# Tail of the expert loop: one more block combined on chip instead of scattered to DRAM, with new homes for the kept rows and final sums split into opened and closed PSUM groups

A Trainium2 kernel in Tile, reviewed for correctness before it was run.

## The reference

~~~python
import math
import jax, jax.numpy as jnp
from jax import lax
import numpy as np
D_MODEL = 1024
BATCH = 1
SEQ = 512
DEPTH = 1
MEM_LEN = 256
CHUNK = 128
A_GROUPS = 8
A_WIDTH = D_MODEL
A_GROUP_DIM = A_WIDTH // A_GROUPS
SB_HEADS = 8
SB_HEAD_DIM = D_MODEL // SB_HEADS
SB_WIDTH = SB_HEADS * SB_HEAD_DIM
Q_BLOCK = 128
MEM_HEADS = 4
MEM_HEAD_DIM = 128
MEM_WIDTH = MEM_HEADS * MEM_HEAD_DIM
N_EXPERTS = 64
TOP_K = 8
N_GROUPS = 8
TOPK_GROUPS = 4
EXPERT_HIDDEN = 256
SHARED_HIDDEN = 256
ROUTED_SCALE = 2.5
MOE_BLOCK = 256
LN_EPS = 1e-5
ALPHA = (2 * DEPTH) ** 0.25
BETA = (8 * DEPTH) ** -0.25
IN_WIDTH = 2 * A_WIDTH + 3 * SB_WIDTH + 2 * D_MODEL
kernel_name = "hybrid_gmlp_stickbreak_mem_moe_deepnorm"
def layer_norm(x, g, b):
    xf = x.astype(jnp.float32)
    mu = jnp.mean(xf, axis=-1, keepdims=True)
    var = jnp.mean(jnp.square(xf - mu), axis=-1, keepdims=True)
    y = (xf - mu) * lax.rsqrt(var + LN_EPS) * g.astype(jnp.float32) + b.astype(jnp.float32)
    return y.astype(x.dtype)
def chunk_gmlp(u, v, ln_g, ln_b, w_s, b_s):
    bsz, seq, _ = u.shape
    n_chunks = seq // CHUNK
    v = layer_norm(v, ln_g, ln_b).reshape(bsz, n_chunks, CHUNK, A_GROUPS, A_GROUP_DIM)
    w = jnp.tril(w_s)
    mixed = jnp.einsum('gts,bcsgd->bctgd', w, v) + b_s.T[None, None, :, :, None]
    return u * mixed.reshape(bsz, seq, A_WIDTH)
def stick_breaking_attention(q, k, v):
    seq = q.shape[1]
    scale = SB_HEAD_DIM ** -0.5
    outs = []
    for i in range(seq // Q_BLOCK):
        q0 = i * Q_BLOCK
        kend = q0 + Q_BLOCK
        qb = q[:, q0:kend]
        kb = k[:, :kend]
        vb = v[:, :kend]
        z = jnp.einsum('bqhd,bkhd->bhqk', qb, kb,
                       preferred_element_type=jnp.float32) * scale
        t_pos = q0 + jnp.arange(Q_BLOCK)
        s_pos = jnp.arange(kend)
        mask = s_pos[None, :] < t_pos[:, None]
        log_stay = jnp.where(mask, jax.nn.log_sigmoid(-z), 0.0)
        log_w = jax.nn.log_sigmoid(z) + lax.cumsum(log_stay, axis=3, reverse=True) - log_stay
        a = jnp.where(mask, jnp.exp(log_w), 0.0)
        outs.append(jnp.einsum('bhqk,bkhd->bqhd', a.astype(v.dtype), vb))
    return jnp.concatenate(outs, axis=1)
def memory_attention(x, mem, w_q, w_kv, w_o):
    bsz, seq, _ = x.shape
    q = (x @ w_q).reshape(bsz, seq, MEM_HEADS, MEM_HEAD_DIM)
    k, v = jnp.split(mem @ w_kv, 2, axis=-1)
    k = k.reshape(bsz, MEM_LEN, MEM_HEADS, MEM_HEAD_DIM)
    v = v.reshape(bsz, MEM_LEN, MEM_HEADS, MEM_HEAD_DIM)
    logits = jnp.einsum('bqhd,bmhd->bhqm', q, k,
                        preferred_element_type=jnp.float32) * (MEM_HEAD_DIM ** -0.5)
    p = jax.nn.softmax(logits, axis=-1).astype(v.dtype)
    o = jnp.einsum('bhqm,bmhd->bqhd', p, v).reshape(bsz, seq, MEM_WIDTH)
    return o @ w_o
def swiglu(x, w_gate, w_up, w_down):
    return (jax.nn.silu(x @ w_gate) * (x @ w_up)) @ w_down
def route(xf, w_router, e_bias):
    n_tok = xf.shape[0]
    scores = jax.nn.sigmoid(xf.astype(jnp.float32) @ w_router.astype(jnp.float32))
    sel = scores + e_bias.astype(jnp.float32)[None, :]
    grouped = sel.reshape(n_tok, N_GROUPS, N_EXPERTS // N_GROUPS)
    group_score = jnp.sum(lax.top_k(grouped, 2)[0], axis=-1)
    _, gidx = lax.top_k(group_score, TOPK_GROUPS)
    gmask = jnp.any(gidx[:, :, None] == jnp.arange(N_GROUPS)[None, None, :], axis=1)
    emask = jnp.repeat(gmask, N_EXPERTS // N_GROUPS, axis=1)
    sel = jnp.where(emask, sel, -jnp.inf)
    _, idx = lax.top_k(sel, TOP_K)
    w = jnp.take_along_axis(scores, idx, axis=1)
    w = w / jnp.sum(w, axis=-1, keepdims=True) * ROUTED_SCALE
    return idx, w
def routed_experts(xf, idx, gate_w, w_gate, w_up, w_down):
    n_tok, d = xf.shape
    n_assign = n_tok * TOP_K
    flat_e = idx.reshape(-1).astype(jnp.int32)
    flat_tok = jnp.repeat(jnp.arange(n_tok, dtype=jnp.int32), TOP_K)
    flat_w = gate_w.reshape(-1)
    order = jnp.argsort(flat_e)
    e_sorted = flat_e[order]
    tok_sorted = flat_tok[order]
    w_sorted = flat_w[order]
    counts = jnp.bincount(flat_e, length=N_EXPERTS).astype(jnp.int32)
    start = jnp.cumsum(counts) - counts
    padded = (counts + MOE_BLOCK - 1) // MOE_BLOCK * MOE_BLOCK
    pad_end = jnp.cumsum(padded)
    pad_start = pad_end - padded
    dest = pad_start[e_sorted] + (jnp.arange(n_assign, dtype=jnp.int32) - start[e_sorted])
    n_blocks = -(-n_assign // MOE_BLOCK) + N_EXPERTS
    n_rows = n_blocks * MOE_BLOCK
    row_tok = jnp.full((n_rows,), n_tok, jnp.int32).at[dest].set(tok_sorted)
    row_w = jnp.zeros((n_rows,), xf.dtype).at[dest].set(w_sorted.astype(xf.dtype))
    block_start = jnp.arange(n_blocks, dtype=jnp.int32) * MOE_BLOCK
    block_e = jnp.minimum(jnp.searchsorted(pad_end, block_start, side='right'),
                          N_EXPERTS - 1).astype(jnp.int32)
    x_pad = jnp.concatenate([xf, jnp.zeros((1, d), xf.dtype)], axis=0)
    def block_fn(args):
        toks, e = args
        xb = x_pad[toks]
        return swiglu(xb, w_gate[e], w_up[e], w_down[e])
    yb = lax.map(block_fn, (row_tok.reshape(n_blocks, MOE_BLOCK), block_e))
    y = yb.reshape(n_rows, d) * row_w[:, None]
    return jax.ops.segment_sum(y, row_tok, num_segments=n_tok + 1)[:n_tok]
def setup_inputs(seed: int = 0) -> dict:
    key = jax.random.key(seed)
    ks = jax.random.split(key, 32)
    f32 = jnp.float32
    def nrm(k, shape, scale):
        return jax.random.normal(k, shape, f32) * scale
    return {
        "x": nrm(ks[0], (BATCH, SEQ, D_MODEL), 1.0),
        "mem": nrm(ks[1], (BATCH, MEM_LEN, D_MODEL), 1.0),
        "ln_in_g": 1.0 + nrm(ks[2], (D_MODEL,), 0.02),
        "ln_in_b": nrm(ks[3], (D_MODEL,), 0.02),
        "w_in": nrm(ks[4], (DEPTH, D_MODEL, IN_WIDTH), D_MODEL ** -0.5),
        "b_in": nrm(ks[5], (DEPTH, IN_WIDTH), 0.02),
        "ln_v_g": 1.0 + nrm(ks[6], (DEPTH, A_WIDTH), 0.02),
        "ln_v_b": nrm(ks[7], (DEPTH, A_WIDTH), 0.02),
        "w_spatial": nrm(ks[8], (DEPTH, A_GROUPS, CHUNK, CHUNK), CHUNK ** -0.5),
        "b_spatial": 1.0 + nrm(ks[9], (DEPTH, A_GROUPS, CHUNK), 0.02),
        "w_out": nrm(ks[10], (DEPTH, D_MODEL, D_MODEL), BETA * D_MODEL ** -0.5),
        "ln1_g": 1.0 + nrm(ks[11], (DEPTH, D_MODEL), 0.02),
        "ln1_b": nrm(ks[12], (DEPTH, D_MODEL), 0.02),
        "w_mem_q": nrm(ks[13], (DEPTH, D_MODEL, MEM_WIDTH), D_MODEL ** -0.5),
        "w_mem_kv": nrm(ks[14], (DEPTH, D_MODEL, 2 * MEM_WIDTH), D_MODEL ** -0.5),
        "w_mem_o": nrm(ks[15], (DEPTH, MEM_WIDTH, D_MODEL), BETA * MEM_WIDTH ** -0.5),
        "ln2_g": 1.0 + nrm(ks[16], (DEPTH, D_MODEL), 0.02),
        "ln2_b": nrm(ks[17], (DEPTH, D_MODEL), 0.02),
        "w_router": nrm(ks[18], (DEPTH, D_MODEL, N_EXPERTS), D_MODEL ** -0.5),
        "router_bias": nrm(ks[19], (DEPTH, N_EXPERTS), 0.01),
        "w_exp_gate": nrm(ks[20], (DEPTH, N_EXPERTS, D_MODEL, EXPERT_HIDDEN), D_MODEL ** -0.5),
        "w_exp_up": nrm(ks[21], (DEPTH, N_EXPERTS, D_MODEL, EXPERT_HIDDEN), D_MODEL ** -0.5),
        "w_exp_down": nrm(ks[22], (DEPTH, N_EXPERTS, EXPERT_HIDDEN, D_MODEL), BETA * EXPERT_HIDDEN ** -0.5),
        "w_sh_gate": nrm(ks[23], (DEPTH, D_MODEL, SHARED_HIDDEN), D_MODEL ** -0.5),
        "w_sh_up": nrm(ks[24], (DEPTH, D_MODEL, SHARED_HIDDEN), D_MODEL ** -0.5),
        "w_sh_down": nrm(ks[25], (DEPTH, SHARED_HIDDEN, D_MODEL), BETA * SHARED_HIDDEN ** -0.5),
        "ln3_g": 1.0 + nrm(ks[26], (DEPTH, D_MODEL), 0.02),
        "ln3_b": nrm(ks[27], (DEPTH, D_MODEL), 0.02),
    }
def reference(x, mem, ln_in_g, ln_in_b, w_in, b_in, ln_v_g, ln_v_b, w_spatial, b_spatial,
              w_out, ln1_g, ln1_b, w_mem_q, w_mem_kv, w_mem_o, ln2_g, ln2_b,
              w_router, router_bias, w_exp_gate, w_exp_up, w_exp_down,
              w_sh_gate, w_sh_up, w_sh_down, ln3_g, ln3_b):
    bsz, seq, d = x.shape
    split_at = [A_WIDTH, 2 * A_WIDTH,
                2 * A_WIDTH + SB_WIDTH,
                2 * A_WIDTH + 2 * SB_WIDTH,
                2 * A_WIDTH + 3 * SB_WIDTH,
                2 * A_WIDTH + 3 * SB_WIDTH + D_MODEL]
    x = layer_norm(x, ln_in_g, ln_in_b)
    for l in range(DEPTH):
        proj = x @ w_in[l] + b_in[l]
        u_a, v_a, q_b, k_b, v_b, g_a, g_b = jnp.split(proj, split_at, axis=-1)
        y_a = chunk_gmlp(jax.nn.gelu(u_a, approximate=False), jax.nn.gelu(v_a, approximate=False),
                         ln_v_g[l], ln_v_b[l], w_spatial[l], b_spatial[l])
        heads = (bsz, seq, SB_HEADS, SB_HEAD_DIM)
        y_b = stick_breaking_attention(q_b.reshape(heads), k_b.reshape(heads),
                                       v_b.reshape(heads)).reshape(bsz, seq, SB_WIDTH)
        merged = jax.nn.sigmoid(g_a) * y_a + jax.nn.sigmoid(g_b) * y_b
        x = layer_norm(ALPHA * x + merged @ w_out[l], ln1_g[l], ln1_b[l])
        m = memory_attention(x, mem, w_mem_q[l], w_mem_kv[l], w_mem_o[l])
        x = layer_norm(ALPHA * x + m, ln2_g[l], ln2_b[l])
        xf = x.reshape(bsz * seq, d)
        idx, gate_w = route(xf, w_router[l], router_bias[l])
        moe = swiglu(xf, w_sh_gate[l], w_sh_up[l], w_sh_down[l]) + \
            routed_experts(xf, idx, gate_w, w_exp_gate[l], w_exp_up[l], w_exp_down[l])
        x = layer_norm(ALPHA * x + moe.reshape(bsz, seq, d), ln3_g[l], ln3_b[l])
    return x
_drawn_inputs = setup_inputs
def setup_inputs(seed=0):
    import zlib
    import numpy as np
    out = dict(_drawn_inputs(seed))
    spreads = {}
    factors = {'ln_v_g': 3.783, 'ln_v_b': 4.184, 'b_spatial': 4.178, 'ln3_g': 2.801, 'ln3_b': 3.118}
    for name, (base, spread) in spreads.items():
        noise = np.random.default_rng([zlib.crc32(name.encode()), seed]).standard_normal(out[name].shape)
        drawn = base * np.exp(spread * noise) if base else spread * noise
        out[name] = __import__('jax').numpy.asarray(drawn.astype(out[name].dtype))
    for name, factor in factors.items():
        out[name] = (out[name] * factor).astype(out[name].dtype)
    return out
~~~

## The kernel before

This version passed the check below.

Parts that the change does not touch are left out, as marked.

~~~python
from contextlib import ExitStack
from itertools import chain
import concourse.bass as bass
import concourse.tile as tile
from concourse import mybir
from concourse.masks import make_identity
from concourse._compat import with_exitstack
FT = mybir.dt.float32
FR = mybir.dt.float32r
BF = mybir.dt.bfloat16
I32 = mybir.dt.int32
AF = mybir.ActivationFunctionType
OP = mybir.AluOpType
PSUM = bass.MemoryType.PSUM
DRAM = bass.MemoryType.DRAM
T = 512
D = 1024
KC = 8
NCH = 4
H = 8
MH = 4
ML = 256
NE = 64
EH = 256
ALPHA = 2.0 ** 0.25
EPS = 1e-5
SCALE = 128.0 ** -0.5
NEG = -1e30
RA, RP, RX = 3, 7, 10
XT = ("x01", "x23", "t01")
@with_exitstack
def decoder_layer(ctx: ExitStack, tc: tile.TileContext, I, out, dbg=None):
    nc = tc.nc
    dbg = dbg or {}
    cp = ctx.enter_context(tc.tile_pool(name="cp", bufs=1, reuse_waits="tile"))
    wq = ctx.enter_context(tc.tile_pool(name="wq", bufs=4, reuse_waits="tile"))
    pp = ctx.enter_context(tc.tile_pool(name="pp", bufs=1, space=PSUM))
    dp = ctx.enter_context(tc.tile_pool(name="dp", bufs=1, space=DRAM))
    sm = ctx.enter_context(tc.tile_pool(name="sm", bufs=4, reuse_waits="tile"))
    wr = ctx.enter_context(tc.tile_pool(name="wr", bufs=1, reuse_waits="tile"))
    ring = Ring(wr, 4)
    xx = ctx.enter_context(tc.tile_pool(name="xx", bufs=1, reuse_waits="tile"))
    xl = ctx.enter_context(tc.tile_pool(name="xl", bufs=1, reuse_waits="tile"))
    xp_ctx = ctx.enter_context(ExitStack())
    xp = xp_ctx.enter_context(tc.tile_pool(name="xp", bufs=1, reuse_waits="tile"))
    x2d = dp.tile([T, D], FT, name="x2d")
    accs = [dp.tile([T, D], FT, name="acc%d" % i) for i in range(2)]
    x2dv = x2d.rearrange("(c t) d -> t c d", t=128)
    accv = [a.rearrange("(c t) d -> t c d", t=128) for a in accs]
    def row_pair(name, tag):
        t = xx.tile([128, 2, D], FT, name=name, tag=tag)
        return [t[:, i] for i in range(2)]
    def accps(i=None):
        return pp.tile([128, 512], FT, name="acc", tag="a", bufs=4)
    def trps():
        return pp.tile([128, 512], FT, name="trp", tag="b", bufs=2)
    def zps():
        return pp.tile([128, 512], FT, name="zp", tag="c", bufs=2)
    idf = cp.tile([128, 128], FT, name="idf")
    make_identity(nc, idf)
    mhalf = cp.tile([128, 80], FT, name="mhalf")[:, 0:1]
    nc.vector.memset(mhalf, -0.5)
    def bcast(src, n):
        return bass.AP(tensor=src.tensor, offset=src.offset, ap=[[0, 128], [1, n]])
    def split(hi, lo, src):
        return nc.scalar.copy(hi, src), nc.vector.tensor_sub(lo, src, hi.bitcast(FT))
    def mm3(ps, s, m, start, stop):
# ... lines 68 to 70 left out
    def wpieces(view, K, N):
# ... lines 72 to 74 left out
        for k0 in range(0, K, per):
            raw.append(ring.tile([128, per, N]))
            nc.sync.dma_start(raw[-1], view[:, k0:k0 + per])
        for k0, r in zip(range(0, K, per), raw):
            for k1 in range(0, per, kk):
                hi = wq.tile([128, kk, N], FR, name="whi", tag="h")
                lo = wq.tile([128, kk, N], FR, name="wlo", tag="l")
# ... lines 82 to 91 left out
    def centred(dst, src, g):
        st = sm.tile([128, 2, 6], FT, name="st", tag="st")
        for j in range(2):
            nc.vector.bn_stats(st[:, j], src[:, j * 512:(j + 1) * 512])
        mv = sm.tile([128, 2], FT, name="mv", tag="mv")
        nc.vector.bn_aggr(mv, st)
        rs = sm.tile([128, 1], FT, name="rs", tag="rs")
# ... lines 99 to 105 left out
    xTh = xp.tile([128, KC, T], FR, name="xTh", tag="xTh")
    xTl = xl.tile([128, KC, T], FR, name="xTl", tag="xTl")
    X = row_pair("X01", "x01") + row_pair("X23", "x23")
    def residual(c, n0, ps, sums, scale=ALPHA):
        sl = X[c][:, n0:n0 + 512]
        nc.vector.scalar_tensor_tensor(sl, sl, scale, ps, op0=OP.mult, op1=OP.add,
                                       accum_out=sums[:, c, n0 // 512:n0 // 512 + 1])
    def norm_in(c, gb, junk):
        nm = sm.tile([128, 1], FT, name="nm", tag="nm")
# ... lines 115 to 117 left out
    def residual_norm(c, sums, gb, junk):
        nm = sm.tile([128, 1], FT, name="nm", tag="nm")
        nc.vector.tensor_scalar(nm, sums[:, c, 0:1], sums[:, c, 1:2], -1.0 / D, op0=OP.add, op1=OP.mult)
        return norm_tail(c, nm, gb, junk)
    def norm_tail(c, nm, gb, junk):
        sq = sm.tile([128, 1], FT, name="sq", tag="sq")
# ... lines 124 to 132 left out
    def xm(k):
        return xTh[:, k], xTl[:, k]
    def transpose_split(hi, lo, src, c):
        sv = src.rearrange("t (p k) -> t k p", k=KC)
        for k0 in range(0, KC, 4):
# ... lines 138 to 140 left out
            sl = (slice(None), slice(k0, k0 + 4), slice(c * 128, (c + 1) * 128))
            last = split(hi[sl], lo[sl], ps)
        return last
    Kf = xx.tile([128, MH, ML], FT, name="Kf", tag="t2")
    Vf = xx.tile([128, 2, 512], FT, name="Vf", tag="t3")
    xv = I["x"][0].rearrange("(c t) d -> t c d", t=128)
    with tc.tile_pool(name="pk", bufs=1, reuse_waits="tile") as pk:
        mth = pk.tile([128, KC, ML], FR, name="mth")
        mtl = pk.tile([128, KC, ML], FR, name="mtl")
        mts = []
        w_kv = I["w_mem_kv"][0].rearrange("(p k) n -> p k n", k=KC)
        for c in range(2):
            mt = pk.tile([128, D], FT, name="mt", tag="mt", bufs=2)
            nc.sync.dma_start(mt, I["mem"][0, c * 128:(c + 1) * 128])
            mts.append(mt)
        for c in range(2):
            on_act, on_dve = transpose_split(mth, mtl, mts[c], c)
# ... lines 158 to 163 left out
        junk = pk.tile([128, D], FT, name="junk")
        brow = pk.tile([56, 128], FT, name="brow")
        acc = [accps() for _ in range(MH)]
        for k, w in chain([w0], wk):
            if k == 4:
# ... lines 169 to 174 left out
        bps = zps()
        nc.tensor.transpose(bps[:, 0:56], brow, idf[0:56, 0:56])
        bcol = cp.tile([128, 56], FT, name="bcol")
        nc.vector.tensor_copy(bcol, bps[:, 0:56])
        for c in range(NCH):
            norm_in(c, gb, junk)
            transpose_split(xTh, xTl, X[c], c)
        acc = [accps() for _ in range(2)]
        for k, w in wpieces(w_kv[:, :, 512:1024], KC, 512):
            for c in range(2):
# ... lines 185 to 189 left out
    def proj_tok(view, N, evac):
        acc = [accps() for _ in range(NCH)]
        for k, w in wpieces(view, KC, N):
            for c in range(NCH):
# ... lines 194 to 196 left out
    def proj_feat(view, N, evac):
        nb = N // 128
        acc = [accps() for _ in range(nb)]
        for k, w in wpieces(view, KC, N):
            for j in range(nb):
# ... lines 202 to 205 left out
    nmask = cp.tile([128, 128], FT, name="nmask")
# ... lines 207 to 209 left out
    ones = cp.tile([128, 1], FT, name="ones")
    nc.vector.memset(ones, 1.0)
    yp_ctx = ctx.enter_context(ExitStack())
    yq = yp_ctx.enter_context(tc.tile_pool(name="yq", bufs=1, reuse_waits="tile"))
    Y = [yq.tile([128, T], FT, name="Y%d" % h, tag="y%d" % h) for h in range(H)]
    with tc.tile_pool(name="pb", bufs=1, reuse_waits="tile") as pb:
        ATh = pb.tile([128, NCH, T], FR, name="ATh")
        ATl = pb.tile([128, NCH, T], FR, name="ATl")
        nc.vector.memset(ATh[:, 3, 256:384].bitcast(FT), 0.0)
        nc.vector.memset(ATl[:, 3, 256:384].bitcast(FT), 0.0)
        def fm_split(tag, base, dst):
            def evac(j, ps):
                hi = pb.tile([128, T], FR, name=tag + "h", tag=tag + "h", bufs=2)
                lo = pb.tile([128, T], FR, name=tag + "l", tag=tag + "l", bufs=2)
                b = bcol[:, base + j:base + j + 1]
                nc.scalar.activation(hi, ps, AF.Identity, bias=b)
                nc.vector.scalar_tensor_tensor(lo, ps, b, hi.bitcast(FT), op0=OP.add, op1=OP.subtract)
                dst.append((hi, lo))
            return evac
        def attend(h, q, k, v):
            for i in range(NCH):
# ... lines 231 to 233 left out
                zp = zps()
                mm3(zp[:, 0:nn], (q[0][:, tq], q[1][:, tq]), (k[0][:, 0:nn], k[1][:, 0:nn]), True, True)
                nc.vector.tensor_tensor(zp[:, tq], zp[:, tq], nmask, op=OP.add)
                be = pb.tile([128, T], FT, name="be", tag="be", bufs=2)
                sy = pb.tile([128, T + 1], FT, name="sy", tag="sy", bufs=1)
                qq = pb.tile([128, T], FT, name="qq", tag="qq", bufs=1)
# ... lines 240 to 246 left out
                for j in range(i + 1):
                    nc.tensor.transpose(ps[:, j], be[:, j * 128:(j + 1) * 128], idf)
                split(ATh[:, 0:i + 1, tq], ATl[:, 0:i + 1, tq], ps[:, 0:i + 1])
            yp = zps()
# ... lines 251 to 255 left out
        for hp in range(H // 2):
# ... lines 257 to 260 left out
            vh = pb.tile([128, NCH, 256], FR, name="vh", tag="vh")
            vl = pb.tile([128, NCH, 256], FR, name="vl", tag="vl")
            bvb = pb.tile([128, 256], FT, name="bvb", tag="bvb", bufs=2)
# ... lines 264 to 276 left out
    up = up_ctx.enter_context(tc.tile_pool(name="up", bufs=1, reuse_waits="tile"))
    U = [up.tile([128, T], FT, name="U%d" % h, tag="u%d" % h) for h in range(H)]
    with tc.tile_pool(name="pa", bufs=1, reuse_waits="tile") as pa:
        V = pa.tile([128, NCH, D], FT, name="V")
        bva = pa.tile([128, D], FT, name="bva")
        nc.scalar.dma_start(bva, bcast(I["b_in"][0, D:2 * D], D))
        bsp = pa.tile([128, H, 128], FT, name="bsp")
        nc.scalar.dma_start(bsp.rearrange("p g t -> p (g t)"), bcast(I["b_spatial"][0], D))
        wsp = pa.tile([128, H, 128], FT, name="wsp")
        nc.scalar.dma_start(wsp, I["w_spatial"][0].rearrange("g t s -> t g s"))
        gbv = ln_load(I["ln_v_g"], I["ln_v_b"])
        def v_block(n0):
            def evac(c, ps):
                sl = V[:, c, n0:n0 + 512]
                nc.vector.tensor_tensor(sl, ps, bva[:, n0:n0 + 512], op=OP.add)
                nc.scalar.activation(sl, sl, AF.Gelu)
            proj_tok(w_in[:, :, D + n0:D + n0 + 512], 512, evac)
        def u_block(n0):
            def evac(j, ps):
                h = n0 // 128 + j
                nc.scalar.activation(U[h], ps, AF.Gelu, bias=bcol[:, h:h + 1])
            proj_feat(w_in[:, :, n0:n0 + 512], 512, evac)
        v_block(0)
        v_block(512)
        wT = pa.tile([128, H, 128], FT, name="wT")
# ... lines 302 to 304 left out
        for g0 in range(0, H, 4):
            ps = trps().rearrange("p (k t) -> p k t", k=4)
            for g in range(4):
                nc.tensor.transpose(ps[:, g], wsp[:, g0 + g], idf)
            nc.vector.tensor_copy(wT[:, g0:g0 + 4], ps)
        for c in range(NCH):
# ... lines 311 to 313 left out
        for g in range(H):
            ps = zps().rearrange("p (c t) -> p c t", c=NCH)
            for c in range(NCH):
                nc.tensor.matmul(ps[:, c], V[:, c, g * 128:(g + 1) * 128], wT[:, g],
                                 start=True, stop=True)
            tm = pa.tile([128, NCH, 128], FT, name="tm", tag="tm", bufs=2)
            nc.vector.tensor_tensor(tm, ps, bsp[:, g][:, None, :].to_broadcast([128, NCH, 128]), op=OP.add)
            uv = U[g].rearrange("p (c t) -> p c t", c=NCH)
            nc.vector.tensor_tensor(uv, uv, tm, op=OP.mult)
    w2x = ctx.enter_context(tc.tile_pool(name="w2x", bufs=1, side="right", reuse_waits="tile"))
    kv_ctx = ctx.enter_context(ExitStack())
    kvp = kv_ctx.enter_context(tc.tile_pool(name="kvp", bufs=1, side="right", reuse_waits="tile"))
    KTh = kvp.tile([128, MH, ML], FR, name="KTh")
    KTl = kvp.tile([128, MH, ML], FR, name="KTl")
    Vl = kvp.tile([128, 2, 512], FR, name="Vl")
    with tc.tile_pool(name="pm", bufs=1, reuse_waits="tile") as pm:
        gb1 = ln_load(I["ln1_g"], I["ln1_b"])
        M = []
        def ga_block(n0):
            def evac(j, ps):
                h = n0 // 128 + j
                sg = pm.tile([128, T], FT, name="sg", tag="sg", bufs=2)
                nc.scalar.activation(sg, ps, AF.Sigmoid, bias=bcol[:, 40 + h:41 + h])
                nc.vector.tensor_tensor(sg, sg, U[h], op=OP.mult)
                nc.vector.tensor_tensor(sg, sg, Y[h], op=OP.add)
                M.append((up.tile([128, T], FR, name="Mh%d" % h, tag="u%d" % h),
                          yq.tile([128, T], FR, name="Ml%d" % h, tag="y%d" % h)))
                split(*M[h], sg)
                if "mT" in dbg:
                    nc.sync.dma_start(dbg["mT"][h * 128:(h + 1) * 128], sg)
            proj_feat(w_in[:, :, 5 * D + n0:5 * D + n0 + 512], 512, evac)
        ga_block(0)
        ga_block(512)
        split(KTh, KTl, Kf)
        Vh = xx.tile([128, 2, 512], FR, name="Vh", tag="t2")
        split(Vh, Vl, Vf)
        w_out = I["w_out"][0].rearrange("(k p) n -> p k n", p=128)
        sums = pm.tile([128, NCH, 2], FT, name="sums")
        junk = pm.tile([128, D], BF, name="junk")
        acc = [accps() for _ in range(NCH)]
        for k, w in wpieces(w_out[:, :, 0:512], KC, 512):
            for c in range(NCH):
                cs = slice(c * 128, (c + 1) * 128)
                mm3(acc[c], (M[k][0][:, cs], M[k][1][:, cs]), w, k == 0, k == KC - 1)
        for c in range(NCH):
            residual(c, 0, acc[c], sums)
        wo = resident(w_out[:, :, 512:1024], KC, 512)
        for c in range(NCH):
            cs = slice(c * 128, (c + 1) * 128)
            ps = accps()
            for k in range(KC):
                mm3(ps, (M[k][0][:, cs], M[k][1][:, cs]), wo[k], k == 0, k == KC - 1)
            residual(c, 512, ps, sums)
            residual_norm(c, sums, gb1, junk)
            transpose_split(xTh, xTl, X[c], c)
    up_ctx.close()
    yp_ctx.close()
    if "x1" in dbg:
        [nc.sync.dma_start(dbg["x1"][c * 128:(c + 1) * 128], X[c]) for c in range(NCH)]
    ring.add(w2x, 2)
    rp_ctx = ctx.enter_context(ExitStack())
    rt = rp_ctx.enter_context(tc.tile_pool(name="rt", bufs=1, reuse_waits="tile"))
    iota1 = cp.tile([128, 128], FT, name="iota1")
    for a in range(2):
        nc.gpsimd.iota(iota1[:, 64 * a:64 * a + 64].rearrange("p (x b y) -> p x b y", x=2, b=8),
                       pattern=[[64, 2], [1, 8], [16, 4]], base=1 + 8 * a, channel_multiplier=0,
                       allow_small_or_imprecise_dtypes=True)
    posm = cp.tile([128, NCH, NE], FT, name="posm")
    PL = 5
    pay = cp.tile([128, NCH, NE, PL], BF, name="pay")
    cnt = cp.tile([128, NE], FT, name="cnt")
    wroh = rt.tile([128, KC, NE], FR, name="wroh")
    wrol = rt.tile([128, KC, NE], FR, name="wrol")
    rb = rt.tile([128, NE], FT, name="rb")
    nc.scalar.dma_start(rb, bcast(I["router_bias"], NE))
    before = rt.tile([128, 128], BF, name="before")
# ... lines 390 to 392 left out
    onesb = rt.tile([128, 128], BF, name="onesb")
    nc.vector.memset(onesb, 1.0)
    nc.gpsimd.iota(pay[:, :, :, 0], pattern=[[0, NCH], [0, NE]], base=0, channel_multiplier=1,
                   allow_small_or_imprecise_dtypes=True)
    nc.gpsimd.iota(pay[:, :, :, 1], pattern=[[128, NCH], [0, NE]], base=-1024, channel_multiplier=0,
                   allow_small_or_imprecise_dtypes=True)
    Mb = rt.tile([128, NCH, NE], BF, name="Mb")
    W = rt.tile([128, NCH, NE], FT, name="W")
    G12 = rt.tile([128, NCH, 12], FT, name="G12")
    nc.vector.memset(G12, NEG)
    g8 = rt.tile([128, NCH, 8], FT, name="g8")
    def scores(c0):
# ... lines 405 to 408 left out
        lTs = rt.tile([NE, 256], FT, name="lTs")
        nc.scalar.copy(lTs, lT)
        lg = zps()[:, 0:2 * NE].rearrange("p (c e) -> p c e", c=2)
        for i in range(2):
            nc.tensor.transpose(lg[:, i], lTs[:, i * 128:(i + 1) * 128], idf[0:NE, 0:NE])
        sc = rt.tile([128, 2, NE], FT, name="sc")
        nc.scalar.activation(sc, lg, AF.Sigmoid)
        return sc
    def choose(c0, sc):
        cc = slice(c0, c0 + 2)
        se = rt.tile([128, 2, NE], FT, name="se")
        nc.vector.tensor_tensor(se, sc, rb[:, None, :].to_broadcast([128, 2, NE]), op=OP.add)
        m8 = rt.tile([128, 2, 8, 8], FT, name="m8")
# ... lines 422 to 428 left out
        gr = rt.tile([128, 2, 12], FT, name="gr")
        for i in range(2):
            nc.vector.match_replace(gr[:, i], g8[:, c0 + i], G12[:, c0 + i], -NEG)
        gk = rt.tile([128, 2, 8], FT, name="gk")
# ... lines 433 to 436 left out
        t8 = rt.tile([128, 2, 8], FT, name="t8")
        su = rt.tile([128, 2], FT, name="su2")
# ... lines 439 to 452 left out
    with tc.tile_pool(name="pc", bufs=1, reuse_waits="tile") as pc:
        gb2 = ln_load(I["ln2_g"], I["ln2_b"])
        wro = pc.tile([128, KC, NE], FT, name="wro")
        nc.scalar.dma_start(wro, I["w_router"][0].rearrange("(p k) n -> p k n", k=KC))
        split(wroh, wrol, wro)
        sums = pc.tile([128, NCH, 2], FT, name="sums")
        junk = pc.tile([128, D], BF, name="junk")
        QTh = pc.tile([128, MH, T], FR, name="QTh")
        QTl = pc.tile([128, MH, T], FR, name="QTl")
        wqm = resident(I["w_mem_q"][0].rearrange("(p k) n -> p k n", k=KC), KC, 512)
        def mem_q(hf, j):
            hs = slice(hf * 256, (hf + 1) * 256)
            js = slice(j * 128, (j + 1) * 128)
            ps = accps()[:, 0:256]
            for k in range(KC):
                mm3(ps, (wqm[k][0][:, js], wqm[k][1][:, js]), (xTh[:, k, hs], xTl[:, k, hs]),
# ... lines 469 to 472 left out
        def softmax(hf, h):
            exs = []
            for c in range(2):
                cs = slice(hf * 256 + c * 128, hf * 256 + (c + 1) * 128)
                zp = zps()
                mm3(zp[:, 0:ML], (QTh[:, h, cs], QTl[:, h, cs]), (KTh[:, h], KTl[:, h]), True, True)
                mx = sm.tile([128, 1], FT, name="mx", tag="mx")
                nc.vector.tensor_reduce(out=mx, in_=zp[:, 0:ML], op=OP.min, axis=mybir.AxisListType.X)
                ex = pc.tile([128, ML], FT, name="ex", tag="ex", bufs=3)
                su = sm.tile([128, 1], FT, name="su", tag="su")
                nc.scalar.activation(ex, zp[:, 0:ML], AF.Exp, scale=-1.0, bias=mx, accum_out=su)
                nc.vector.reciprocal(su, su)
                nc.vector.tensor_scalar(ex, ex, su, None, op0=OP.mult)
                exs.append(ex)
            return exs
        def weights_T(exs):
            PTh = pc.tile([128, 2, 256], FR, name="PTh", tag="PTh", bufs=2)
            PTl = pc.tile([128, 2, 256], FR, name="PTl", tag="PTl", bufs=2)
            ps = trps().rearrange("p (j t) -> p j t", j=2)
            for c in range(2):
                for j in range(2):
                    nc.tensor.transpose(ps[:, j, c * 128:(c + 1) * 128], exs[c][:, j * 128:(j + 1) * 128], idf)
            split(PTh, PTl, ps)
            return PTh, PTl
        def values(hf, h, P):
            hs = slice(hf * 256, (hf + 1) * 256)
            op = accps()[:, 0:256]
            ds_ = slice(h * 128, (h + 1) * 128)
            for j in range(2):
                mm3(op, (Vh[:, j, ds_], Vl[:, j, ds_]), (P[0][:, j], P[1][:, j]), j == 0, j == 1)
            split(QTh[:, h, hs], QTl[:, h, hs], op)
        def mem_o(c, n0):
            cs = slice(c * 128, (c + 1) * 128)
            ps = accps()
            for k in range(MH):
                w = (wo[k][0][:, n0:n0 + 512], wo[k][1][:, n0:n0 + 512])
                mm3(ps, (QTh[:, k, cs], QTl[:, k, cs]), w, k == 0, k == MH - 1)
            residual(c, n0, ps, sums)
        def norm(c):
            last = residual_norm(c, sums, gb2, junk)
            nc.scalar.dma_start(x2dv[:, c], X[c])
            return last
        def finish(c):
            last = transpose_split(xTh, xTl, X[c], c)
            ax = pc.tile([128, D], FT, name="ax", tag="ax", bufs=1)
            nc.scalar.activation(ax, X[c], AF.Copy, scale=ALPHA)
            nc.scalar.dma_start(accv[0][:, c], ax)
            return last
        for j in range(MH - 1):
            mem_q(0, j)
# ... lines 523 to 532 left out
        for i, (hf, h) in enumerate(heads):
            P = weights_T(z)
            if i + 1 < len(heads):
                z = softmax(*heads[i + 1])
            fill[i]()
# ... lines 538 to 549 left out
        sc = scores(0)
        last = finish(3)
        with tc.issue_after(last[1].ins):
            choose(0, sc)
        choose(2, scores(2))
# ... lines 555 to 559 left out
    for c in range(NCH):
        o = pps[:, c * NE:(c + 1) * NE]
        nc.tensor.matmul(o, before, Mb[:, c], start=True, stop=c == 0)
        for cc in range(c):
            nc.tensor.matmul(o, onesb, Mb[:, cc], start=False, stop=cc == c - 1)
    nc.vector.scalar_tensor_tensor(posm, pps[:, 0:NCH * NE].rearrange("p (c e) -> p c e", c=NCH), 1.0, Mb,
                                   op0=OP.add, op1=OP.mult)
    cps = zps()
    for c in range(NCH):
        nc.tensor.matmul(cps[:, 0:NE], onesb, Mb[:, c], start=c == 0, stop=c == NCH - 1)
    nc.vector.tensor_copy(cnt, cps[:, 0:NE])
    def shared(between):
        with tc.tile_pool(name="sh", bufs=1, reuse_waits="tile") as sh:
            HTh = sh.tile([128, 2, T], FR, name="HTh")
            HTl = sh.tile([128, 2, T], FR, name="HTl")
            wsg = resident(I["w_sh_gate"][0].rearrange("(p k) n -> p k n", k=KC), KC, EH)
            wsu = resident(I["w_sh_up"][0].rearrange("(p k) n -> p k n", k=KC), KC, EH)
            for hf in range(2):
                hs = slice(hf * 256, (hf + 1) * 256)
                for j in range(2):
                    js = slice(j * 128, (j + 1) * 128)
                    pg, pu = accps()[:, 0:256], accps()[:, 0:256]
                    for w, ps in ((wsg, pg), (wsu, pu)):
                        for k in range(KC):
                            mm3(ps, (w[k][0][:, js], w[k][1][:, js]), (xTh[:, k, hs], xTl[:, k, hs]),
                                k == 0, k == KC - 1)
                    SG = sh.tile([128, 256], FT, name="SG", tag="SG", bufs=2)
# ... lines 587 to 590 left out
            stage = xp.tile([128, NCH, D], FT, name="stage", tag="xTh")
            wsd = ring.tile([128, 2, D])
            nc.sync.dma_start(wsd, I["w_sh_down"][0].rearrange("(k p) n -> p k n", p=128))
            for n0 in (0, 512):
                hi = wq.tile([128, 2, 512], FR, name="shi", tag="h")
                lo = wq.tile([128, 2, 512], FR, name="slo", tag="l")
                split(hi, lo, wsd[:, :, n0:n0 + 512])
                for c in range(NCH):
                    cs = slice(c * 128, (c + 1) * 128)
                    ps = accps()
                    for k in range(2):
                        mm3(ps, (HTh[:, k, cs], HTl[:, k, cs]), (hi[:, k], lo[:, k]), k == 0, k == 1)
                    nc.scalar.copy(stage[:, c, n0:n0 + 512], ps)
                    if n0:
                        nc.scalar.dma_start(accv[1][:, c], stage[:, c])
    kv_ctx.close()
    w2a = ctx.enter_context(tc.tile_pool(name="w2a", bufs=1, side="right", reuse_waits="tile"))
    ea = ctx.enter_context(tc.tile_pool(name="ea", bufs=2, side="right", reuse_waits="tile"))
    late = []
    mark = [None]
    xgs = []
    for i in range(4):
        t = ea.tile([128, D], FT, name="xg%d" % i, tag="xg%d" % i, bufs=1)
        nc.gpsimd.memset(t, 0.0)
        xgs.append(t)
    def gather(idx):
        xg = xgs.pop(0)
        nc.gpsimd.indirect_dma_start(out=xg, out_offset=None, in_=x2d,
                                     in_offset=bass.IndirectOffsetOnAxis(ap=idx, axis=0),
                                     bounds_check=T - 1, oob_is_err=False)
        return xg
    def load_gu(gate_v, up_v):
        halves = []
        for k0 in (0, 4):
            t = ring.tile([128, 2, 4, EH])
            for j, v in enumerate((gate_v, up_v)):
                nc.sync.dma_start(t[:, j], v[:, k0:k0 + 4])
            halves.append(t)
        return halves
    def load_d(down_v):
        t = ring.tile([128, 2, D])
        nc.sync.dma_start(t, down_v)
        return t
    def block_x(xg, slot):
        xb = late[1][:, slot]
        transpose_split(xb[:, :, 0], xb[:, :, 1], xg, 0)
        xgs.append(xg)
    def block_up(wgu, slot, half, hp):
        x = late[1][:, slot]
        for k0 in range(4 * half, 4 * half + 4, 2):
            hi = wq.tile([128, 2, 2, EH], FR, name="ehi", tag="h")
            lo = wq.tile([128, 2, 2, EH], FR, name="elo", tag="l")
            split(hi, lo, wgu[half][:, :, k0 - 4 * half:k0 - 4 * half + 2].rearrange("p g k n -> p k g n"))
            for j in range(2):
                k = k0 + j
                m = (hi[:, j].rearrange("p g n -> p (g n)"), lo[:, j].rearrange("p g n -> p (g n)"))
                mm3(hp, (x[:, k, 0], x[:, k, 1]), m, k == 0, k == KC - 1)
    def block_h(hp, gate):
        hh = late[0].tile([128, EH], FT, name="hh", tag="hh")
# ... lines 650 to 653 left out
        for k in range(2):
            nc.tensor.transpose(hps[:, k], hv[:, k], idf)
        hth = late[0].tile([128, 2, 128], FR, name="hth", tag="hth")
        htl = late[0].tile([128, 2, 128], FR, name="htl", tag="htl")
        split(hth, htl, hps[:, 0:2])
        return hth, htl
    def down_split(wd):
        w = []
        for k in range(2):
            hi = wq.tile([128, D], FR, name="dhi", tag="h")
            lo = wq.tile([128, D], FR, name="dlo", tag="l")
            split(hi, lo, wd[:, k])
            w.append((hi, lo))
        return w
    def down(w, h):
        yps = [accps(), accps()]
        for k in range(2):
            for j in range(2):
                js = slice(j * 512, (j + 1) * 512)
                mm3(yps[j], (h[0][:, k], h[1][:, k]), (w[k][0][:, js], w[k][1][:, js]), k == 0, k == 1)
        return yps
    def block_keep(yps, idx):
        tok = sm.tile([128, 1], FT, name="tok", tag="nm")
        nc.vector.tensor_copy(tok, idx)
        if not ohs:
            o = ring.tile([128, 4, T], FR)
            ohs.extend(o[:, i] for i in range(4))
        oh = ohs.pop(0)
        y = ring.tile([128, 2, D], FR)
        hi, lo = y[:, 0], y[:, 1]
        nc.vector.tensor_scalar(oh, iotaT, tok, None, op0=OP.is_equal)
        for j in range(2):
            js = slice(j * 512, (j + 1) * 512)
            split(hi[:, js], lo[:, js], yps[j])
        return oh, hi, lo
    def kept_rows(kept, c, n0, more=None):
        ps = accps()
        last = 2 * len(kept) - 1
        i = 0
        if more:
            nc.tensor.matmul(ps, idf, more[c][:, n0:n0 + 512], start=True, stop=False)
            i, last = 1, last + 1
        for oh, hi, lo in kept:
            for y in (hi, lo):
                nc.tensor.matmul(ps, oh[:, c * 128:(c + 1) * 128], y[:, n0:n0 + 512], start=i == 0, stop=i == last)
                i += 1
        return ps
    def block_down(w, h, idx, acc):
        yps = down(w, h)
        ys = late[0].tile([128, D], FT, name="ys", tag="ys")
        nc.scalar.copy(ys[:, 0:512], yps[0])
        nc.scalar.copy(ys[:, 512:1024], yps[1])
        nc.gpsimd.indirect_dma_start(out=accs[acc], out_offset=bass.IndirectOffsetOnAxis(ap=idx, axis=0),
                                     in_=ys, in_offset=None, bounds_check=T - 1, oob_is_err=False,
                                     compute_op=OP.add)
    EB = 8
    idxs = ea.tile([128, NE + 1], I32, name="idxs", bufs=1)
    gates = ea.tile([128, NE + 1], FT, name="gates", bufs=1)
    def finish_lists(lps, e0, n):
        sl = slice(e0, e0 + n)
        gl = ea.tile([128, 2, EB], FT, name="gl", tag="gl")
# ... lines 715 to 721 left out
    t3 = xx.tile([128, 2048], BF, name="io2", tag="t3")
# ... lines 723 to 727 left out
    def lists(es):
        n = len(es)
        lps = zps()[:, 0:n * PL].rearrange("p (e j) -> p e j", e=n)
        for i in range(0, n, 2):
            e = es[i]
            oh = ea.tile([128, 2 * NCH, 64, 2], BF, name="oh", tag="oh")
            nc.vector.tensor_tensor(oh, iotab[:, None].to_broadcast([128, 2 * NCH, 64, 2]),
                                    posb[:, e:e + 2].rearrange("p e c i -> p (e c) i")[:, :, None, :]
                                    .to_broadcast([128, 2 * NCH, 64, 2]), op=OP.is_equal)
            for j in range(2):
                for c in range(NCH):
                    nc.tensor.matmul(lps[:, i + j], oh[:, j * NCH + c].rearrange("p s i -> p (s i)"),
                                     pay[:, c, e + j], start=c == 0, stop=c == NCH - 1)
        finish_lists(lps, column[es[0]], n)
# ... lines 742 to 749 left out
    oend = cp.tile([128, NE], FT, name="oend")
    obeg = cp.tile([128, NE], FT, name="obeg")
    jj = cp.tile([128, 1], FT, name="jj")
    novi = cp.tile([1, 1], I32, name="novi")
# ... lines 754 to 761 left out
    def overflow_list(op_):
        t1 = op_.tile([128, NE], FT, name="t1")
        eid = op_.tile([128, 1], FT, name="eid")
        nc.vector.scalar_tensor_tensor(t1, oend, jj, ones.to_broadcast([128, NE]), op0=OP.is_le, op1=OP.mult,
                                       accum_out=eid)
        eii = op_.tile([1, 1], I32, name="eii")
        nc.vector.tensor_scalar(eii, eid[0:1], float(NE - 1), None, op0=OP.min)
        es = bass.ds(nc.vector.value_load(eii[0:1, 0:1], min_val=0, max_val=NE - 1), 1)
        base = op_.tile([128, 1], FT, name="base")
        nc.vector.tensor_scalar(base, obeg[:, es], jj, -128.0, op0=OP.subtract, op1=OP.mult)
        iob = op_.tile([128, 128], FT, name="iob")
        nc.vector.tensor_scalar(iob, iota1, base, 128.0, op0=OP.add, op1=OP.add)
        oh = op_.tile([128, NCH, 128], BF, name="oh2")
        nc.vector.tensor_tensor(oh, iob[:, None, :].to_broadcast([128, NCH, 128]),
                                posm[:, :, es].to_broadcast([128, NCH, 128]), op=OP.is_equal)
        pb20 = op_.tile([128, NCH, PL], BF, name="pb20")
        nc.vector.tensor_copy(pb20, pay[:, :, es].rearrange("p c e j -> p c (e j)"))
        nc.vector.tensor_scalar(jj, jj, 1.0, None, op0=OP.add)
        return eii, oh, pb20
    def overflow_entry(oh, pb20):
        lps = zps()[:, 0:PL].rearrange("p (e j) -> p e j", e=1)
        for c in range(NCH):
            nc.tensor.matmul(lps[:, 0], oh[:, c], pb20[:, c], start=c == 0, stop=c == NCH - 1)
        finish_lists(lps, column[None], 1)
    def views(e):
# ... lines 787 to 790 left out
    AHEAD = 4
# ... lines 792 to 797 left out
    def first_rows():
        late.extend([None, xl.tile([128, 2, KC, 2, 128], FR, name="xb", tag="xTl")])
        block_x(gx.pop(queue[0]), 0)
    shared(first_rows)
    ring.add(w2a, 2, RA)
    ring.add(xx, tags=XT, at=RX)
    rp_ctx.close()
    xp_ctx.close()
    w2b_ctx = ctx.enter_context(ExitStack())
    w2b = w2b_ctx.enter_context(tc.tile_pool(name="w2b", bufs=1, reuse_waits="tile"))
    ring.add(w2b, 2, RP)
    ep = w2b_ctx.enter_context(tc.tile_pool(name="ep", bufs=2, reuse_waits="tile"))
    late[0] = ep
    opl = w2b_ctx.enter_context(tc.tile_pool(name="opl", bufs=1, reuse_waits="tile"))
    N = len(queue)
    done = [AHEAD, EB]
    def fetch_next():
        i, n = done
        if i == len(fetch):
            return
        e = fetch[i]
        if i + 1 < len(fetch) and fetch[i + 1] is None:
            with tc.issue_after(mark[0].ins):
                ovx.extend(overflow_list(opl))
# ... lines 822 to 824 left out
        done[0] += 1
        if n < len(plain) and len([f for f in fetch[i + 1:i + 3] if f in plain[n:]]):
            lists(plain[n:n + EB])
            done[1] += EB
    def block_views(n):
        return overflow_views(ovx[0]) if queue[n] is None else views(queue[n])
    def prepare_x(n):
        block_x(gx.pop(queue[n]), n % 2)
        fetch_next()
    kept, ohs = [], []
    ovx = []
    vs = block_views(0)
# ... lines 837 to 839 left out
    for n in range(N):
        if n == N - 6:
            ring.drop(XT)
            iotaT = xx.tile([128, T], FT, name="iotaT", tag="t3")
            nc.gpsimd.iota(iotaT, pattern=[[1, T]], base=0, channel_multiplier=0,
                           allow_small_or_imprecise_dtypes=True)
        idx, gt = entry(queue[n])
        hp = accps()
        block_up(gu, n % 2, 0, hp)
        if prev:
            h = block_h(prev[1], prev[3])
        block_up(gu, n % 2, 1, hp)
        down_v = vs[2]
        if n + 1 < N:
            vs = block_views(n + 1)
            gu = load_gu(*vs[0:2])
        if prev:
            wd = down_split(prev[0])
        if n + 1 < N:
            prepare_x(n + 1)
        if n == N - 1:
            kept.append(block_keep(down(wd, h), prev[2]))
        elif prev:
            block_down(wd, h, prev[2], n % 2 if n < N - 8 else 1)
        prev = (load_d(down_v), hp, idx, gt)
        if n == N - 1:
            X[:] = row_pair("y01", "x01") + row_pair("y23", "x23")
            for c in range(NCH):
                nc.sync.dma_start(X[c], accv[0][:, c])
            fg, fb = row_pair("fin", "t01")
            junk = xx.tile([128, D], FT, name="junk", tag="t2")
            nc.scalar.dma_start(fg, bcast(I["ln3_g"], D))
            nc.scalar.dma_start(fb, bcast(I["ln3_b"], D))
            X1 = []
            for c0 in (0, 2):
                t = ring.tile([128, 2, D])
                X1 += [t[:, 0], t[:, 1]]
            for c in range(NCH):
                nc.sync.dma_start(X1[c], accv[1][:, c])
    kept.append(block_keep(down(down_split(prev[0]), block_h(prev[1], prev[3])), prev[2]))
    nov = nc.values_load(novi[0:1, 0:1], min_val=1, max_val=32)
    with tc.For_i(1, nov, 1):
        eii, *ov = overflow_list(opl)
        overflow_entry(*ov)
        idx, gt = entry(None)
        xg = gather(idx)
        vs = overflow_views(eii)
        gu, wd = load_gu(*vs[0:2]), load_d(vs[2])
        block_x(xg, 0)
        hp = accps()
        block_up(gu, 0, 0, hp)
        block_up(gu, 0, 1, hp)
        more = [block_keep(down(down_split(wd), block_h(hp, gt)), idx)]
        for c in range(NCH):
            for n0 in (0, 512):
                sl = X[c][:, n0:n0 + 512]
                nc.vector.tensor_tensor(sl, sl, kept_rows(more, c, n0), op=OP.add)
    ov_ = out[0].rearrange("(c t) d -> t c d", t=128)
    sums = opl.tile([128, NCH, 2], FT, name="fsums")
    def add_kept(c):
        for n0 in (0, 512):
            residual(c, n0, kept_rows(kept, c, n0, X1), sums, 1.0)
    def write_out(c, rs):
        w = D // 2 if c == NCH - 1 else D
        for i in range(0, D, w):
            sl = slice(i, i + w)
            nc.vector.scalar_tensor_tensor(X[c][:, sl], X[c][:, sl], rs, fb[:, sl], op0=OP.mult, op1=OP.add)
            nc.scalar.dma_start(ov_[:, c, sl], X[c][:, sl])
    add_kept(0)
    for c in range(NCH):
        if c + 1 < NCH:
            add_kept(c + 1)
        rs = residual_norm(c, sums, (fg, None), junk)
        write_out(c, rs)
class Ring:
    def __init__(self, pool, n):
        self.slots, self.n = [], 0
# ... lines 917 to 920 left out
    def drop(self, tags):
        self.slots = [s for s in self.slots if s[1] not in tags]
    def tile(self, shape, dtype=FT):
        pool, tag = self.slots.pop(0)
        self.slots.append((pool, tag))
        return pool.tile(shape, dtype, name="wraw", tag=tag, bufs=1)
_INS = ["x", "mem", "ln_in_g", "ln_in_b", "w_in", "b_in", "ln_v_g", "ln_v_b", "w_spatial", "b_spatial",
# ... lines 928 to 930 left out
def kernel(**inputs):
    import numpy as np
    import concourse.bacc as bacc
    from concourse.bass_utils import run_bass_kernel_spmd
    nc = bacc.Bacc("TRN2", target_bir_lowering=False, num_devices=1)
    arrays, aps = {}, {}
    for name in _INS:
        a = np.ascontiguousarray(inputs[name])
        arrays["in_%s_dram" % name] = a
        aps[name] = nc.dram_tensor("in_%s_dram" % name, a.shape, mybir.dt.from_np(a.dtype),
                                   kind="ExternalInput").ap()
    out = nc.dram_tensor("out_0_dram", (1, T, D), FT, kind="ExternalOutput").ap()
# ... lines 943 to 947 left out
~~~

## The change

The last three expert blocks, rather than two, are kept in SBUF as a one-hot matrix and hi/lo rows, so the final read of the DRAM accumulator waits on one fewer scatter-add. The first kept block reuses the two `ys` slots, and the overflow block uses the `wq` weight-split buffers, so the ring of 8 KiB slots does not have to grow. The final sums start early: three PSUM groups are opened with the accumulator rows and the first two kept blocks. Each is closed with the third block just before its residual add.

~~~diff
--- before.py
+++ after.py
@@ -678,25 +678,33 @@
         if not ohs:
             o = ring.tile([128, 4, T], FR)
             ohs.extend(o[:, i] for i in range(4))
         oh = ohs.pop(0)
-        y = ring.tile([128, 2, D], FR)
-        hi, lo = y[:, 0], y[:, 1]
+        if not kept:
+            hi, lo = [late[0].tile([128, D], FR, name="yk", tag="ys") for _ in range(2)]
+        elif len(kept) == 3:
+            hi, lo = [wq.tile([128, D], FR, name="yk", tag=t) for t in "hl"]
+        else:
+            y = ring.tile([128, 2, D], FR)
+            hi, lo = y[:, 0], y[:, 1]
         nc.vector.tensor_scalar(oh, iotaT, tok, None, op0=OP.is_equal)
         for j in range(2):
             js = slice(j * 512, (j + 1) * 512)
             split(hi[:, js], lo[:, js], yps[j])
         return oh, hi, lo
-    def kept_rows(kept, c, n0, more=None):
+    def kept_rows(kept, c, n0):
+        return close_rows(kept, c, n0, accps(), True)
+    def open_rows(kept, c, n0, more):
         ps = accps()
+        nc.tensor.matmul(ps, idf, more[c][:, n0:n0 + 512], start=True, stop=False)
+        return close_rows(kept, c, n0, ps, False, False)
+    def close_rows(kept, c, n0, ps, start=False, stop=True):
         last = 2 * len(kept) - 1
         i = 0
-        if more:
-            nc.tensor.matmul(ps, idf, more[c][:, n0:n0 + 512], start=True, stop=False)
-            i, last = 1, last + 1
         for oh, hi, lo in kept:
             for y in (hi, lo):
-                nc.tensor.matmul(ps, oh[:, c * 128:(c + 1) * 128], y[:, n0:n0 + 512], start=i == 0, stop=i == last)
+                nc.tensor.matmul(ps, oh[:, c * 128:(c + 1) * 128], y[:, n0:n0 + 512],
+                                 start=start and i == 0, stop=stop and i == last)
                 i += 1
         return ps
     def block_down(w, h, idx, acc):
         yps = down(w, h)
@@ -856,9 +864,9 @@
         if prev:
             wd = down_split(prev[0])
         if n + 1 < N:
             prepare_x(n + 1)
-        if n == N - 1:
+        if n >= N - 2:
             kept.append(block_keep(down(wd, h), prev[2]))
         elif prev:
             block_down(wd, h, prev[2], n % 2 if n < N - 8 else 1)
         prev = (load_d(down_v), hp, idx, gt)
@@ -895,11 +903,21 @@
                 sl = X[c][:, n0:n0 + 512]
                 nc.vector.tensor_tensor(sl, sl, kept_rows(more, c, n0), op=OP.add)
     ov_ = out[0].rearrange("(c t) d -> t c d", t=128)
     sums = opl.tile([128, NCH, 2], FT, name="fsums")
+    halves = [(c, n0) for c in range(NCH) for n0 in (0, 512)]
+    begun = []
+    def begin():
+        if halves:
+            c, n0 = halves.pop(0)
+            begun.append(open_rows(kept[0:2], c, n0, X1))
+    for i in range(3):
+        begin()
     def add_kept(c):
         for n0 in (0, 512):
-            residual(c, n0, kept_rows(kept, c, n0, X1), sums, 1.0)
+            ps = begun.pop(0)
+            residual(c, n0, close_rows(kept[2:], c, n0, ps), sums, 1.0)
+            begin()
     def write_out(c, rs):
         w = D // 2 if c == NCH - 1 else D
         for i in range(0, D, w):
             sl = slice(i, i + w)
~~~

## The check

The check is the build for the chip, then a run in the instruction-level simulator with its race detector on. The run must end, and the outputs must be finite and agree with the reference within bounds. The ways it can end:

A. it passes
B. a data race: two accesses to the same memory (SBUF, PSUM or DRAM) that nothing orders, a PSUM bank conflict among them
C. a semaphore race: a wait that different increments can meet, or an increment or clear that is not ordered with a wait and can change what the wait sees
D. deadlock or hang: instructions wait on each other for ever, whether the build finds the cycle, the simulator stops, or the run times out
E. NaN or inf turns up in an output or on the way
F. wrong values: finite, but they differ from the reference by more than the check allows
G. a read of memory that was never written or still holds another tile's data, or an access out of bounds
H. the build refuses the kernel: no space, an operand or instruction that the hardware rules do not allow, or a check of the builder such as low-precision accumulation
I. the chip stops the program with an error

## The review, before the run

**Ring slots (highest risk).** A kept tile lives until the final matmuls, so a ring slot coming round to it would deadlock. The ring has 4+2+2+3+2 = 13 slots, and 10 after `ring.drop(XT)` at N-6. Allocations counted from n = N-2:
- 0 and 1 are gu(N-1), 2 is `o`, 3 is d(N-2).
- At n = N-1, 4 is `y` for the second kept block, 5 is d(N-1), 6 and 7 are X1.
- After the loop, 8 is `y` for the third kept block.
- In the `For_i`, `load_gu` takes 9 and 10, and `load_d` takes 11.

Numbers 10 and 11 fall on slots 0 and 1, the spent gu(N-1). The long-lived slots 2, 4, 6, 7 and 8 are never asked for again. Going back, `o` follows half of gu(N-4), and X1 follows d(N-4) and half of gu(N-2). All of those are read earlier in program order. Keeping the first block's `y` in the ring would have put allocation 12 on `o`; the new placement avoids that.

**`ys` slots.** `ep` has bufs=2, and the first kept block takes both slots as `yk`. They wait for the scatters of blocks N-5 and N-4, which depend on nothing later. `block_down` is the only other user of the tag and is not called once `n >= N - 2`, so nobody asks for a third slot. Both shapes are 4 KiB per partition. A tag shared by FT and FR tiles already occurs with `Mh` on `u%d`.

**`wq` slots in the `For_i`.** `len(kept) == 3` holds only there. Each tag gets four `ehi`/`elo`, two `dhi`/`dlo` and one `yk` per trip over 4 buffers. Nothing takes a `wq` tile after `yk` inside the body, so its hold until `kept_rows` blocks nothing.

**One-hot slices.** `o` holds four: three kept and one overflow. The body is traced once, so `ohs.pop(0)` runs exactly four times. `iotaT` is written at N-6, before its new first use at N-2.

**PSUM.** `accps` has 4 banks and each tile fills one bank. Three groups are opened. Each `add_kept` step closes the oldest, reads it in `residual`, and opens the next. The fourth open uses the spare bank; the fifth waits for the first residual, already issued. The skill's PSUM page says a start flag clears written bits only in its own bank, so the other open groups keep their sums.

**Start and stop flags.**
- `open_rows` sets start on the `idf` matmul and passes `False, False` for its four kept matmuls.
- The closing call has `last = 1`, no start, and stop on its second matmul.
- `kept_rows(more, ...)` passes start=True with the default stop=True, a complete group.

**Order of halves.** `halves` runs (0,0), (0,512), (1,0) and so on, the order in which `add_kept` pops `begun`. There are eight opens, three up front and five inside, for eight closes. Later `begin()` calls find the list empty.

**Values.** Block N-3 now leaves the scatter and enters `kept` exactly once; blocks N-2 and N-1 follow. The last scatter is at n = N-3, traced before the `accv` loads. The one-hot product with hi and lo is the arithmetic already used for two blocks. X1 enters each half once.

**Ordering.** `split` reads each `yps` bank on ACT, then on DVE, and the DVE instruction needs `hi`, so the two reads are ordered. Tile tracks the remaining dependencies on tiles, including the DRAM accumulators. `o[:, 3]` is written in the `For_i` while the other slices stay untouched.

**Scoping.** `block_keep` reads `kept` from the enclosing function, bound before its first call. `halves` in `load_gu` is a separate local.

The place that deserves the least trust is the long-held storage across the `For_i`: the ring, both `ys` slots and `wq`. The counts close.

Chances: A 91%, B 1%, C 1%, D 3%, E 0.5%, F 1.5%, G 1%, H 1%, I 0%.

Forecast: A.

## The result

The version passed the check.

## An earlier try

An earlier version of this change deadlocked:

~~~text
DeadlockException: Deadlock detected!
Tile wraw_12522 (needed by I-12368, BassTileLoopBlock from kernel.py::884) is waiting for a slot of tag 'w2' of pool 'wr' (bufs=1); all of that tag's slots are held by wraw_12207.
If the tiles on a line above must be live at the same time, raise bufs= for their tag or give some of them another tag.
  line 956, in kernel: with tile.TileContext(nc) as tc:
~~~

From that version to this one:

~~~diff
--- before.py
+++ after.py
@@ -673,20 +673,25 @@
                 mm3(yps[j], (h[0][:, k], h[1][:, k]), (w[k][0][:, js], w[k][1][:, js]), k == 0, k == 1)
         return yps
     def block_keep(yps, idx):
         tok = sm.tile([128, 1], FT, name="tok", tag="nm")
         nc.vector.tensor_copy(tok, idx)
         if not ohs:
             o = ring.tile([128, 4, T], FR)
             ohs.extend(o[:, i] for i in range(4))
         oh = ohs.pop(0)
-        y = ring.tile([128, 2, D], FR)
-        hi, lo = y[:, 0], y[:, 1]
+        if not kept:
+            hi, lo = [late[0].tile([128, D], FR, name="yk", tag="ys") for _ in range(2)]
+        elif len(kept) == 3:
+            hi, lo = [wq.tile([128, D], FR, name="yk", tag=t) for t in "hl"]
+        else:
+            y = ring.tile([128, 2, D], FR)
+            hi, lo = y[:, 0], y[:, 1]
         nc.vector.tensor_scalar(oh, iotaT, tok, None, op0=OP.is_equal)
         for j in range(2):
             js = slice(j * 512, (j + 1) * 512)
             split(hi[:, js], lo[:, js], yps[j])
         return oh, hi, lo
     def kept_rows(kept, c, n0):
         return close_rows(kept, c, n0, accps(), True)
     def open_rows(kept, c, n0, more):
         ps = accps()
~~~

## Which parts matter

Each of these was run through the same check:

- the change without its part at lines 682 to 683 (from `y = ring.tile([128, 2, D], FR)`) of the kernel before: deadlocked ("DeadlockException: Deadlock detected! / Tile wraw_12522 (needed by I-12368, BassTileLoopBlock from kernel.py::884) is waiting for a slot of tag 'w2' of pool 'wr' (bufs=1); all of that tag's slots are held by wraw_12207. / If the tiles on a line above must be live at the same time, raise bufs= for their tag or give some of them another tag.")

## Why

Two things had to hold: the slot of a long-lived kept tile must not be asked for by a ring allocation that is needed before that tile's last read, and each final sum must keep its partial total between opening and closing. The earlier try and the run with a part left out decide the first.

**Ring, by count.** The ring has 13 slots, and 10 after `ring.drop(XT)` at n = N-6. `Ring.tile` hands them out in turn (`self.slots.pop(0)`, then append), each with `bufs=1`. Count allocations from the start of trip N-2.
- This version: gu 0 and 1, `o` 2, d 3. In trip N-1 the second kept `y` is 4, d is 5 and X1 is 6 and 7. After the loop the third `y` is 8. The `For_i` takes 9, 10 and 11. Allocations 10 and 11 fall on slots 0 and 1, whose gu tiles are spent.
- Earlier try, every `y` in the ring: `o` 2, first `y` 3, d 4, second `y` 5, d 6, X1 7 and 8, third `y` 9. The `For_i` then takes 10 and 11 for `load_gu`, 12 for `load_d` and 13 for its own `y`. Allocation 12 falls on `o` and 13 on the first `y`.

**The deadlock in code order.** By this count the holder is taken in trip N-2, inside `block_keep`. The waiter is taken later, inside the `For_i`. The tool reports the waiter as "needed by I-12368, BassTileLoopBlock", so the loop as a unit waits for the holder's release.

That release cannot come first. `o` gives one slice to the loop itself (`oh = ohs.pop(0)`). The first `y` is read by the final sums, whose `residual` calls need the X that the loop updates. By the ring order, tag 'w2' of pool 'wr' is the slot of the first `y`, so the message names the second of the two collisions, allocation 13.

Reverting only the lines that begin at `y = ring.tile([128, 2, D], FR)` gave the same deadlock, so at least one of the new homes for the rows is necessary. That run removes both homes together. By count each is needed: without the `ys` home `load_d` reaches `o`, and without the `wq` home the loop's own `y` becomes allocation 12 and reaches `o`. Neither half alone was run.

**The borrowed slots.** With `n >= N - 2`, `block_down` last runs at n = N-3, so no `ys` tile follows the two `yk`. Their predecessors are released by scatters that wait for nothing later. In the loop `yk` is the last `wq` tile of its tag, after four `ehi`/`elo` and two `dhi`/`dlo`. A further `wq` request behind it could have had to wait for the `kept_rows` matmuls (not run).

**Partial sums.** `open_rows` starts with `start=True, stop=False` and passes `False, False` on. `add_kept` closes with `kept[2:]` and the defaults `start=False, stop=True`. If the closing call passed `start=True`, its first matmul would overwrite the accumulator rows and two kept blocks (not run).

Each open group has its own bank of the four. The page PSUM — Partial Sum Buffer of the Trainium skill says a start clears bits only in its own bank, so opening one group leaves the others' sums intact. `halves` and `begun` are both first-in, first-out, with eight opens and eight closes.

**Each block once.** `kept` grows at n = N-2, at n = N-1 and after the loop. `kept[0:2]` and `kept[2:]` cover the three without overlap.

**Not settled.** `For_i(1, nov, 1)` may run no trip when `nov` is 1. The evidence does not show whether the overflow body executed, so the values of its `wq` path may be untested. No timing is shown.

## On a chip

The pass does not show that the earlier start saves time on a chip, since no timing is shown. It also leaves the open-and-close sums to be compared with a reference there: the Trainium skill's PSUM page says that a mistake with the written bits gives wrong numbers and no error, though the code gives each open group its own bank.

## The review in hindsight

The review was right, and the deciding step was the numbered list of ring allocations. It ended with "Keeping the first block's `y` in the ring would have put allocation 12 on `o`; the new placement avoids that." The earlier try deadlocked on a `wr` ring slot needed by the loop block, a ring collision of the kind that sentence counts, though on the slot of the first `y` and not on `o`, and the run without the new placement failed the same way.

It also closed the question the fix raises, whether the borrowed slots have later claimants: "`block_down` is the only other user of the tag and is not called once `n >= N - 2`" and "Nothing takes a `wq` tile after `yk` inside the body".

One real gap is small. The review checked that the `wq` home is safe but did not work out why it is needed. By the same count, a ring `y` inside the `For_i` would itself be allocation 12 and land on `o`. It also did not mention that the loop might run no trip in the check, which limits what a pass says about the overflow values.

## What to carry to other kernels

When a change keeps one more tile alive to the end of a kernel that hands out slots in rotation, number every allocation from the first long-lived tile to the last request, including those inside a later loop block. A request inside that loop that comes round to an earlier tile used in the loop, or read after it by work that depends on the loop, can deadlock at build. When the cure is to borrow another tag's slots, check that no later request for that tag needs the borrowed slot before the borrowed tile's last read. For a PSUM group split into an opening and a closing call, check that only the first matmul carries the start flag and that groups open together, each with its own start, sit in different banks or quadrants.
